# A change to a kernel

A Trainium2 kernel in raw Bass. Each change is traced through the code before it is run; then its result is given, and at the end why.

## The inputs

From the reference program:

~~~python
D_MODEL = 2048
BATCH = 1
SEQ = 256
DEPTH = 1
GRID_W = 64
D_MIX = D_MODEL
NH_A = 4
DH_A = D_MIX // 2 // NH_A
W_A = NH_A * DH_A
NH_B = 8
DH_B = (D_MIX - W_A) // NH_B
W_B = NH_B * DH_B
CHUNK = 64
WIN_ROWS_MAX = 8
WIN_COLS = 16
D_FF = ((8 * D_MODEL // 3 + 255) // 256) * 256
CONV_W = 3
N_MOD = 6
N_GATES = 4 * NH_A
IN_SIZES = (W_A, W_A, W_A, W_A, N_GATES, W_B, W_B, W_B)
IN_COLS = sum(IN_SIZES)
IN_SPLITS = tuple(int(s) for s in np.cumsum(IN_SIZES)[:-1])
EPS = 1e-6
HEAD_DIM = 64
A_Q_HEADS = 16
A_KV_HEADS = 4
A_GROUP = A_Q_HEADS // A_KV_HEADS
WINDOW = 128
B_HEADS = 16
BLOCK = 128
D_FF_2 = ((8 * D_MODEL // 3 + 255) // 256) * 256
A_Q_W = A_Q_HEADS * HEAD_DIM
A_KV_W = A_KV_HEADS * HEAD_DIM
B_W = B_HEADS * HEAD_DIM
IN_SPLITS_2 = (A_Q_W, A_KV_W, A_KV_W, B_W, B_W, B_W, D_MODEL, D_MODEL)
IN_WIDTH = sum(IN_SPLITS_2)
IN_OFFSETS = tuple(int(o) for o in np.cumsum(IN_SPLITS_2)[:-1])
_drawn_inputs = setup_inputs
def setup_inputs(seed=0):
    out = dict(first_inputs(seed))
    for name, value in second_inputs(seed + 1).items():
        if name != "x":
            out[name + "_2"] = value
    return out
def setup_inputs(seed=0):
    import zlib
    import numpy as np
    out = dict(_drawn_inputs(seed))
    spreads = {}
    factors = {'g_norm1': 7.778,
     'g_head_a': 8.0,
     'rpb': 8.0,
     'g_norm2': 7.418,
     'conv_b': 8.0,
     'norm_mix_g_2': 5.243,
     'sink_logits_2': 20.412,
     'norm_ffn_g_2': 4.088,
     'norm_final_g_2': 7.626}
    for name, (base, spread) in spreads.items():
        noise = np.random.default_rng([zlib.crc32(name.encode()), seed]).standard_normal(out[name].shape)
        drawn = base * np.exp(spread * noise) if base else spread * noise
        out[name] = __import__('jax').numpy.asarray(drawn.astype(out[name].dtype))
    for name, factor in factors.items():
        out[name] = (out[name] * factor).astype(out[name].dtype)
    return out
~~~

## The kernel

This version passes the check below. Parts that the changes do not touch are left out, as marked.

~~~python
from contextlib import ExitStack
import concourse.bass as bass
from concourse import mybir
F32 = mybir.dt.float32
F32R = mybir.dt.float32r
I32 = mybir.dt.int32
U16 = mybir.dt.uint16
ALU = mybir.AluOpType
ACT = mybir.ActivationFunctionType
AX_X = mybir.AxisListType.X
P = 128
S = 256
ST = S // P
CW = 512
KB = 2
RING = 4
# ... lines 17 to 20 left out
class Gemm:
# ... lines 22 to 29 left out
    def block(self, i, e, j):
        return self.block0 + e * self.nb + j + i * (2 * self.nb)
    def kt(self, j):
        return self.k0 + (j + self.rot) % self.nb * KB
    def slot(self, e, j):
        return (e * self.nb + j) % RING
# ... lines 36 to 41 left out
    def bank(self, e):
        return (self.chunk0 + e) % 2
    def col(self, i, e):
        return self.col0 + e * self.col_e + i * self.col_i
def walk(eng, chunks, step, cut=0, peel=False):
    step(0, 0, True)
    pairs = (chunks - 1) // 2
# ... lines 49 to 69 left out
def two_blocks(nc, x, c, w_ada, b_ada, g_norm1, w_in, b_gates, g_head_a, rpb, w_out, g_norm2, w_up,
# ... lines 71 to 73 left out
    DT = D // P
# ... lines 75 to 78 left out
    WA = HA * DA
# ... lines 80 to 96 left out
        last = gemms[-1] if gemms else None
# ... lines 98 to 102 left out
    g_in_a0 = gemm(w_in, 3 * WA // CW, kts=HK1)
# ... lines 104 to 118 left out
    def sb(name, shape, dt=F32, scope=ctx):
        return scope.enter_context(nc.sbuf_tensor(name, shape, dt))
    def sem(name):
        return ctx.enter_context(nc.semaphore(name))
    with ctx:
# ... lines 124 to 131 left out
        w_hi = sb("w_hi", [P, RING, KB, CW], F32R)
        w_lo = sb("w_lo", [P, RING, KB, CW], F32R)
        xres = sb("xres", [P, ST, D])
        h_hi = sb("h_hi", [P, DT, S], F32R)
        h_lo = sb("h_lo", [P, DT, S], F32R)
# ... lines 137 to 142 left out
        ones = sb("ones", [P, P])
# ... lines 144 to 146 left out
        mod = sb("mod", [P, 4, DT])
# ... lines 148 to 176 left out
        hf = gate2[:, 0:1024].rearrange("p (b a s) -> p b a s", b=2, a=2)
# ... lines 178 to 241 left out
        gp = [ctx.enter_context(nc.psum_tensor(f"gp{i}", [P, ST, CW], F32)) for i in range(2)]
        tp = ctx.enter_context(nc.psum_tensor("tp", [P, 4, CW], F32))
        raw_landed = [sem(f"raw_landed{i}") for i in range(RING)]
        hi_ready = sem("hi_ready")
        lo_ready = sem("lo_ready")
        block_used = sem("block_used")
# ... lines 248 to 264 left out
        mod_ready = sem("mod_ready")
# ... lines 266 to 268 left out
        const_ready = sem("const_ready")
# ... lines 270 to 285 left out
        xt_ready = sem("xt_ready")
        h_full = sem("h_full")
# ... lines 288 to 290 left out
        h_high = sem("h_high")
# ... lines 292 to 411 left out
        HB_NORM0, HB_ML, HB_NORM1, HB_NORM2 = 0, NP8, NP8 + 4, 2 * NP8 + 4
# ... lines 413 to 434 left out
        SW = carve(7424, 64).rearrange("p (b a n) -> p b a n", b=2, a=4)
# ... lines 436 to 461 left out
        block = ctx.enter_context(nc.Block())
        @block.sync
        def _(sp):
            def load(g, i, e, j):
                b = g.block(i, e, j)
                if not isinstance(b, int) or b >= RING:
                    sp.wait_ge(lo_ready, b - (RING - 1))
# ... lines 469 to 471 left out
            def prime(g):
                for j in range(RING):
                    load(g, 0, 0, j)
# ... lines 475 to 506 left out
            def stream(g, nxt=None, each=None):
                def step(i, e, first):
                    for j in range(g.nb):
                        if not (first and j < RING):
                            load(g, i, e, j)
                        if each:
                            each(i, e, j, first)
                (walk_unrolled if each else walk)(sp, g.chunks, step)
                if nxt:
                    prime(nxt)
# ... lines 517 to 560 left out
        def _(pool):
# ... lines 562 to 571 left out
            nc.gpsimd.memset(ones[:, :], 1.0).then_inc(const_ready, 1)
# ... lines 573 to 582 left out
            nc.gpsimd.affine_select(out=mask_b[:, P:S], in_=mask_b[:, P:S], compare_op=ALU.is_ge, fill=NEG,
                                    base=0, pattern=[[-1, P]], channel_multiplier=1
                                    ).then_inc(const_ready, 1)
# ... lines 586 to 612 left out
            def add_x(g, buf, c_):
                for t in range(ST):
                    pool.wait_ge(drained[t], g.chunk0 + c_ + 1)
                    xs = xres[:, t, c_ * CW:(c_ + 1) * CW]
                    nc.gpsimd.tensor_tensor(xs, xs, buf[:, c_ % 2, t, :], ALU.add).then_inc(x_final, 1)
            pool.wait_ge(mod_ready, 2)
# ... lines 619 to 665 left out
            for h in range(HS):
# ... lines 667 to 669 left out
                nc.gpsimd.tensor_scalar(TB[:, h % 2], ND, slope, None, ALU.mult).then_inc(sw_bias, 1)
# ... lines 671 to 678 left out
            def step_b(i, e, first):
                for t in range(ST):
                    pool.wait_ge(drained[t], g_brb.chunk(i, e) + 1)
                    m = gates2[:, t, bass.ds(g_brb.col(i, e), CW)]
                    nc.gpsimd.tensor_tensor(m, m, gates2[:, t, bass.ds(D + g_brb.col(i, e), CW)],
                                            ALU.add).then_inc(merged, 1)
# ... lines 685 to 689 left out
        @block.scalar
        def _(act):
            link = chain(act_chain, act)
            def split(g, i, e, j):
                b, s = g.block(i, e, j), g.slot(e, j)
                act.wait_ge(raw_landed[s], 16 * (g.turn(i, e, j) + 1))
                if not isinstance(b, int) or b >= RING:
                    act.wait_ge(block_used, b - (RING - 1))
                nc.scalar.copy(w_hi[:, s], raw[:, s]).then_inc(hi_ready, 1)
            def prime(g, js=range(RING)):
                for j in js:
                    split(g, 0, 0, j)
            def stream(g, drain, side=None, each=None, nxt=None, tail=None, unrolled=False, peel=False,
                       ahead=RING):
                def step(i, e, first):
                    for j in range(g.nb):
                        if not (first and j < ahead):
                            split(g, i, e, j)
                        if j == RING - 1 and not first:
                            drain(i if e else i - 1, 1 - e)
                        if each:
                            each(i, e, j, first)
                    if side and not first and e == 0:
                        side(i - 1)
                if unrolled:
                    walk_unrolled(act, g.chunks, step)
                else:
                    walk(act, g.chunks, step, peel=peel)
                if nxt:
                    prime(nxt, range(RING - 1 if tail else RING))
                if tail:
                    chunk_done(g, (g.chunks - 1) // 2, (g.chunks - 1) % 2)
                    tail()
                    prime(nxt, (RING - 1,))
                drain((g.chunks - 1) // 2, (g.chunks - 1) % 2)
            def chunk_done(g, i, e):
                act.wait_ge(block_used, g.done(i, e))
            def drain_proj(g, dst, col0):
                def drain(i, e):
                    chunk_done(g, i, e)
                    nc.scalar.copy(dst[:, 0, bass.ds(col0 + i * 2 * CW + e * CW, CW)], gp[g.bank(e)][:, 0, :]
# ... lines 731 to 740 left out
                    nc.scalar.activation(junk[:, :], xres[:, t, c * CW:(c + 1) * CW], ACT.Square,
                                         accum_out=ssq[:, t, c:c + 1]).then_inc(sq_ready, 1)
            def root(n):
                act.wait_ge(ms_ready, n + 1)
                nc.scalar.activation(stat[:, 4:6], stat[:, 2:4], ACT.Sqrt).then_inc(rms_ready, 1)
            def added(g, c, done0):
                return lambda t: act.wait_ge(x_final, done0 + ST * c + t + 1)
            def drained_to(g, c):
                return lambda t: act.wait_ge(drained[t], g.chunk0 + c + 1)
            def high_affine(kps):
# ... lines 751 to 756 stand in the diff
                        kt = 2 * kp + a
                        last = nc.scalar.activation(hf[:, kp % 2, a], tp[:, kp % 4, a * S:(a + 1) * S],
                                                    ACT.Identity, bias=mod[:, 0, kt:kt + 1],
                                                    scale=mod[:, 1, kt:kt + 1])
                    last.then_inc(h_full, 1)
                    act.wait_ge(h_full, kp + 1)
                    nc.scalar.copy(h_hi[:, 2 * kp:2 * kp + 2, :], hf[:, kp % 2]).then_inc(h_high, 1)
            def high(g, full0, src, shift):
                for kp in range(NP8):
                    if kp == HAND:
                        split(g, 0, 0, RING)
                    act.wait_ge(h_full, full0 + kp + 1)
                    if kp < RAW0:
                        nc.scalar.copy(h_hi[:, 2 * kp:2 * kp + 2, :], src[:, kp % 2]).then_inc(h_high, 1)
# ... lines 771 to 774 left out
                        continue
                    for a in range(2):
                        kt = 2 * kp + a
                        last = nc.scalar.activation(h_hi[:, kt, :], src[:, kp % 2, a], ACT.Identity,
                                                    bias=shift[:, kt:kt + 1])
                    last.then_inc(h_high, 1)
            def high_direct(base, kps, dst, scale=None):
                for kp in kps:
                    act.wait_ge(xt_ready, base + kp + 1)
                    src = tp[:, kp % 4, :].rearrange("p (a s) -> p a s", a=2)
                    if scale is None:
                        last = nc.scalar.copy(dst[:, 2 * kp:2 * kp + 2, :], src)
                    else:
                        for a in range(2):
                            kt = 2 * kp + a
                            last = nc.scalar.activation(dst[:, kt, :], src[:, a], ACT.Identity,
                                                        scale=scale[:, kt:kt + 1])
                    last.then_inc(h_high, 1)
# ... lines 793 to 806 left out
            rows(0, VC["gfin"], g_final)
            rows(1, 0, conv_w[0, 0])
            rows(1, FT, conv_w[0, 1])
            rows(2, 0, conv_w[0, 2])
            rows(2, FT, conv_b[0])
            act.wait_ge(vec_t, 1)
            nc.scalar.copy(vcol[:, 0, :], tp[:, 0, 0:104]).then_inc(vec_ready, 1)
            nc.scalar.copy(vcol[:, 1:3, 0:2 * FT], tp[:, 1:3, 0:2 * FT]).then_inc(vec_ready, 1)
            act.preload_act_table(ACT.Sqrt)
            for c_ in range(4):
                square(0, c_, lambda t: act.wait_ge(x_landed[t], 16))
# ... lines 818 to 828 stand in the diff
                for t in range(ST):
                    c_ = 2 * i + e
                    nc.scalar.copy(first_proj(c_, t), as_proj(c_, gp[g_in_a0.bank(e)][:, t, :])
                                   ).then_inc(drained[t], 1)
            for c_ in range(g_in_a0.chunks):
                for j in range(g_in_a0.nb):
                    if c_:
                        split(g_in_a0, c_ // 2, c_ % 2, j)
                    if c_ and j == 3:
                        drain_half((c_ - 1) // 2, (c_ - 1) % 2)
            prime(g_in_a1, (0, 1))
# ... lines 840 to 842 left out
            prime(g_in_a1, (2,))
            high_affine((6,))
            prime(g_in_a1, (3,))
            drain_half((g_in_a0.chunks - 1) // 2, (g_in_a0.chunks - 1) % 2)
# ... lines 847 to 855 left out
            stream(g_in_a1, no_drain, each=in_a1_each, nxt=g_in_b, unrolled=True)
# ... lines 857 to 863 left out
            def bias(n):
# ... lines 865 to 872 left out
            def mlstm(k):
                if k == 1:
                    act.wait_ge(gt_ready, 1)
                    link(nc.scalar.activation(ga_t[:, 0:2, :], fg, ACT.Abs))
                    link(nc.scalar.activation(ga_t[:, 0:2, :], ga_t[:, 0:2, :], ACT.Exp, scale=-1.0))
                    nc.scalar.activation(ga_t[:, 0:2, :], ga_t[:, 0:2, :], ACT.Ln, bias=1.0).then_inc(gl_ln, 1)
                if k == 4:
                    act.wait_ge(gm_ready, 1)
                    nc.scalar.activation(fg, fg, ACT.Exp, scale=-1.0).then_inc(em_ready, 1)
# ... lines 882 to 886 left out
                if k in BIAS_AT:
                    bias(BIAS_AT.index(k))
# ... lines 889 to 900 left out
                if part == 2:
                    act.wait_ge(ml_arg, h + 1)
                    act.wait_ge(gc_ready, 1)
                    for a, n, t, q in ((0, 256, 0, 0), (256, 128, 1, 0), (384, 128, 0, 2), (512, 256, 1, 2)):
                        nc.scalar.activation(ml_e[:, a:a + n], ml_e[:, a:a + n], ACT.Exp,
                                             bias=gcol[:, t, q, h:h + 1]).then_inc(ml_exp, 1)
# ... lines 907 to 918 left out
            stream(g_in_b, drain_proj(g_in_b, proj, QB0), each=at(g_in_b, mlstm), nxt=g_in_o, unrolled=True)
            def neighbours(k):
# ... lines 921 to 927 left out
                if 0 <= n < HB:
                    act.wait_ge(na_max, n + 1)
                    for t in range(ST):
                        nc.scalar.activation(na_sc[:, n % 2, t], na_sc[:, n % 2, t], ACT.Exp,
                                             bias=nst[:, n % 2, 0, t:t + 1],
# ... lines 933 to 951 left out
            def na_high():
                act.wait_ge(na_stored, HB)
                act.wait_ge(block_used, g_in_o.block0 + HB + 4)
# ... lines 955 to 971 left out
            stream(g_in_o, drain_o, each=at(g_in_o, neighbours), nxt=g_out, unrolled=True)
# ... lines 973 to 998 left out
            def drain_u(i, e):
                if e == 0:
                    chunk_done(g_up, i, e)
                    for t in range(ST):
                        act.wait_ge(drained[t], g_up.chunk(i, e))
                        nc.scalar.copy(u_planes(i, t), bank_planes(g_up.bank(e), t)).then_inc(drained[t], 1)
# ... lines 1005 to 1050 left out
            def scaled_drain(g, dst, rows):
                def drain(i, e):
# ... lines 1053 to 1055 left out
                    nc.scalar.activation(dst[:, 0, bass.ds(i * 2 * CW + e * CW, CW)], gp[g.bank(e)][:, 0, :],
                                         ACT.Identity, scale=rows[:, 0:1]).then_inc(drained[0], 1)
# ... lines 1058 to 1069 left out
            def mixers(k):
# ... lines 1071 to 1075 left out
                if SW0 <= k < SK0:
# ... lines 1077 to 1083 left out
                    if h < HS:
# ... lines 1085 to 1087 left out
                        for t, (a, n) in enumerate(((0, P), (P, S))):
                            nc.scalar.activation(SC[:, h % 2, a:a + n], SC[:, h % 2, a:a + n], ACT.Exp,
                                                 bias=SW[:, h % 2, 1, t:t + 1],
                                                 accum_out=SW[:, h % 2, 2, t:t + 1])
                        nc.scalar.activation(SW[:, h % 2, 3, 0:2], SW[:, h % 2, 1, 0:2], ACT.Exp,
                                             bias=sink[:, h:h + 1]).then_inc(sw_exp, 1)
# ... lines 1094 to 1105 left out
                if SK1 <= k < SK_END:
# ... lines 1107 to 1113 left out
                    if h < HS and h % 2 == 0:
# ... lines 1115 to 1123 left out
                        for u in range(2):
                            nc.scalar.activation(LL[:, u], LL[:, u], ACT.Ln, bias=1.0).then_inc(sk_l, 1)
# ... lines 1126 to 1134 left out
            def mixed_high(kps=range(4, NP8)):
                act.wait_ge(o2_out, HS if kps[-1] >= 4 else HS // 2)
                for kp in kps:
                    nc.scalar.copy(h_hi[:, 2 * kp:2 * kp + 2, :], mixer_out(kp)).then_inc(o2_hi, 1)
            mixers_at = at(g_in2b, mixers)
            def in2b_each(i, e, j, first):
                mixers_at(i, e, j, first)
                if 2 * i + e == g_in2b.chunks - 1 and j >= 4:
                    act.wait_ge(block_used, g_in2b.block(i, e, j - 4) + 1)
                    mixed_high((j - 4,))
            stream(g_in2b, scaled_drain(g_in2b, gates2, rows2), each=in2b_each, nxt=g_bra,
                   tail=mixed_high, unrolled=True)
# ... lines 1147 to 1167 left out
            high_direct(HB_NORM3, (6, 7), h_hi, gain3)
# ... lines 1169 to 1172 left out
            def drain_gate(i, e):
                if e == 0:
                    chunk_done(g_up2, i, e)
                    for t in range(ST):
                        act.wait_ge(drained[t], g_up2.chunk(i, e))
                        act.wait_ge(rows_ready, 2)
                        nc.scalar.activation(ff[:, 0, t, :], gp[g_up2.bank(e)][:, t, :], ACT.Silu,
                                             scale=rstd[:, 4, t:t + 1]).then_inc(drained[t], 1)
# ... lines 1181 to 1196 left out
            stream(g_up2, drain_gate, side=swiglu_side, each=up2_each, nxt=g_down2)
# ... lines 1198 to 1210 left out
            def scaled(t, c0, c1, q):
                xs = xres[:, t, c0:c1]
                nc.scalar.activation(xs, xs, ACT.Identity, scale=rstd[:, 5, t:t + 1]).then_inc(half_out[q], 1)
# ... lines 1214 to 1222 left out
            last_root(0)
            act.wait_ge(final_rstd, 1)
            act.wait_ge(gained, ST * 3)
            scaled(0, 0, D // 2, 0)
            last_square(1)
            last_root(1)
            act.wait_ge(final_rstd, 2)
            scaled(1, 0, D // 2, 2)
            act.wait_ge(half_out[2], 1)
            act.dma_start(out[0, P:S, 0:D // 2], xres[:, 1, 0:D // 2]).then_inc(out_landed, 16)
# ... lines 1233 to 1239 stand in the diff
                    o = gp[g.bank(e)][:, t, :]
# ... lines 1241 to 1259 stand in the diff
                            each(i, e, j, first)
                    if by_rows:
                        pe.wait_ge(lo_ready, g.block(i, e, g.nb - 1) + 1)
                        for t in range(ST):
                            for j in (g.nb - 2, g.nb - 1):
                                for k in range(KB):
                                    last = products(e, j, k, t)
                                if t == 1:
                                    last.then_inc(block_used, 1)
                            if t == 0:
                                last.then_inc(first_rows, 1)
                (walk_unrolled if unrolled else walk)(pe, g.chunks, step)
            def h_pairs(base):
                return lambda j: pe.wait_ge(h_ready, base + j + 1)
            def transpose_x(n, kps, full0):
                pe.wait_ge(diag_ready, ST * (n + 1))
                for kp in kps:
                    if kp >= 4:
                        pe.wait_ge(h_full, full0 + kp - 3)
                    for a in range(2):
                        kt = 2 * kp + a
                        for t in range(ST):
                            last = mm(tp[:, kp % 4, a * S + t * P:a * S + (t + 1) * P],
                                      xres[:, t, kt * P:(kt + 1) * P], diag[:, t, :], start=True, stop=True)
                    last.then_inc(xt_ready, 1)
            def transpose_raw(kps):
                for kp in kps:
                    if kp == 3:
                        pe.wait_ge(rrow_ready, 1)
                    if kp >= 4:
                        pe.wait_ge(h_full, NP8 + kp - 3)
                    for a in range(2):
                        kt = 2 * kp + a
                        for t in range(ST):
                            last = nc.tensor.transpose(tp[:, kp % 4, a * S + t * P:a * S + (t + 1) * P],
                                                       xres[:, t, kt * P:(kt + 1) * P], ident[:, :])
                    last.then_inc(xt_ready, 1)
# ... lines 1297 to 1299 left out
            def transpose_in(base, kps, src, col0, ready=None):
                for kp in kps:
                    if kp >= 4:
                        pe.wait_ge(h_ready, base + kp - 3)
                    for a in range(2):
                        kt = 2 * kp + a
                        for t in range(ST):
                            if ready:
                                ready(t)
                            last = nc.tensor.transpose(tp[:, kp % 4, a * S + t * P:a * S + (t + 1) * P],
                                                       src[:, t, col0 + kt * P:col0 + (kt + 1) * P], ident[:, :])
                    last.then_inc(xt_ready, 1)
            def sum_rows():
                for u in range(2):
                    for m in range(4):
                        last = mm(tp[32 * m:32 * m + 32, 3, :], pick[:, 2 * DT - 1 - u:4 * DT - 1 - u],
# ... lines 1316 to 1323 left out
            def sum_broadcast(src, bank):
                for q in range(4):
                    last = mm(bank(q), ones[:, :], src[:, q * CW:(q + 1) * CW],
# ... lines 1327 to 1330 left out
            def shift_bias(half):
                mm(tp[:, 3, 0:DT].rearrange("p (u k) -> p u k", u=2), brow,
                   ident[0:2 * DT, 0:2 * DT].rearrange("p (u k) -> p u k", u=2)[:, :, half * HK1:(half + 1) * HK1],
                   start=True, stop=False)
            def shift_product(n):
                pe.wait_ge(ada1_landed[n % 4], 16 * (n // 4 + 1))
                for m in range(2):
                    last = mm(gp[1][32 * m:32 * m + 32, 0, :], c_pad[:, n, :],
                              ada1[1][:, n % 4, m * CW:(m + 1) * CW], start=n == 0, stop=n == DT - 1)
                last.then_inc(sh_used, 1)
            def scale_rows(dst, half):
                pe.wait_ge(sc_summed, DT * (half + 1))
                for m in range(2):
                    last = mm(dst[64 + 32 * m:96 + 32 * m], pick[:, 2 * DT - 1:4 * DT - 1],
                              ada_sum[:, half, m * CW:(m + 1) * CW], start=True, stop=True)
                return last
            def shift_rows(dst, half):
                pe.wait_ge(sh_summed, DT * (half + 1) - len(SH_PE))
                for m in range(2):
                    mm(dst[32 * m:32 * m + 32], pick[:, 2 * DT - 1:4 * DT - 1],
                       ada_sum[:, 2 + half, m * CW:(m + 1) * CW], start=True, stop=True)
            def columns(half):
                pe.wait_ge(row_ready, half + 1)
                for q in range(4):
                    last = mm(tp[:, 3, q:q + 13:4], half_rows[:, q * P:(q + 1) * P], ident[:, 0:97:32],
                              start=False, stop=q == 3)
                last.then_inc(mod_sum, 1)
            pe.wait_ge(ident_ready, 1)
            pe.wait_ge(c_landed, 16)
            nc.tensor.transpose(tp[:, 3, 0:DT], vrows[0:DT, 0, :], ident[0:DT, 0:DT]).then_inc(c_t, 1)
            pe.wait_ge(b_landed, 16)
# ... lines 1362 to 1369 stand in the diff
                        last = nc.tensor.transpose(tp[:, m, 0:r], vrows[0:r, m, :], ident[0:r, 0:r])
                    last.then_inc(vec_t, 1)
                if n in (11, 12, 13):
                    pe.wait_ge(vec_ready, 2)
# ... lines 1374 to 1382 stand in the diff
                    transpose_x(0, (4, 5, 6), 0)
                if b == g_in_a0.chunks * g_in_a0.nb - 3:
                    pe.wait_ge(h_full, 4)
                    shift_rows(tp[:, 3, :], 1)
                    scale_rows(tp[:, 3, :], 1).then_inc(row_summed, 1)
                if b == g_in_a0.chunks * g_in_a0.nb - 2:
# ... lines 1389 to 1395 stand in the diff
                    transpose_x(0, (7,), 0)
            stream(g_in_a1, h_hi, h_lo, 0, h_pairs(HB_NORM0 + NP8 // 2), each=in_a1_each, unrolled=True)
            def mlstm(k):
                if k == 0:
                    pe.wait_ge(wg_split, 1)
                    for kt in range(DT):
                        o = tp[:, 0, 0:S]
                        mm(o, wg_hi[:, kt, :], h_hi[:, kt, :], start=kt == 0, stop=False)
                        mm(o, wg_hi[:, kt, :], h_lo[:, kt, :], start=False, stop=False)
                        last = mm(o, wg_lo[:, kt, :], h_hi[:, kt, :], start=False, stop=kt == DT - 1)
# ... lines 1406 to 1430 left out
                if part == 2:
# ... lines 1432 to 1438 left out
                    for n in range(2):
                        mm(tp[:, 2, :], sel_one[:, h, :], m_rows[n][:, :], start=n == 0, stop=n == 1)
                    pe.wait_ge(ml_tq, 2 * h + 2)
                    for t in range(ST):
                        for d in range(2):
                            last = mm(tp[:, 3, t * S:(t + 1) * S], ml_qk[:, 1, d, t * P:(t + 1) * P],
                                      ml_qk[:, 0, d, :], start=d == 0, stop=d == 1)
                    last.then_inc(ml_s, 1)
                if part == 5:
# ... lines 1448 to 1450 left out
                    for (t, q), parts in terms.items():
                        for m, (a, ks) in enumerate(parts):
                            last = mm(tp[:, 2 * t + q, 0:DA + 1], ml_e[:, a:a + P], v1[:, ks, h, :],
                                      start=m == 0, stop=m == len(parts) - 1)
# ... lines 1455 to 1457 left out
            stream(g_in_b, h_hi, h_lo, 0, lambda j: None, each=at(g_in_b, mlstm), unrolled=True)
            def neighbours(k):
# ... lines 1460 to 1475 left out
                if 0 <= n < HB:
# ... lines 1477 to 1479 left out
                    for t in range(ST):
                        last = mm(tp[:, 1, t * S:(t + 1) * S], na_qk[:, n % 2, 0, t * P:(t + 1) * P],
# ... lines 1482 to 1521 left out
            pe.wait_ge(mod_ready, 4)
# ... lines 1523 to 1528 left out
            pe.wait_ge(mod_ready, 5)
# ... lines 1530 to 1545 left out
            def down_each(i, e, j, first):
# ... lines 1547 to 1549 left out
                if first and j == 16:
                    pe.wait_ge(mod_ready, 7)
# ... lines 1552 to 1650 left out
            stream(g_bra, h_hi, h_lo, 0, lambda j: pe.wait_ge(o2_lo, j + 1))
# ... lines 1652 to 1657 left out
            stream(g_brb, h_hi, h_lo, WA // P, lambda j: pe.wait_ge(o2_lo, g_bra.nb + j + 1), each=merge_each)
# ... lines 1659 to 1667 left out
            stream(g_down2, a_hi, a_lo, 0, lambda j: pe.wait_ge(ff_lo, g_up.chunks // 2 + j // 2 + 1),
                   rows_end=True, unrolled=True)
        @block.vector
        def _(dve):
            link = chain(dve_chain, dve)
            V = nc.vector
            def split(g, i, e, j):
                s = g.slot(e, j)
                dve.wait_ge(hi_ready, g.block(i, e, j) + 1)
                V.tensor_tensor(w_lo[:, s], raw[:, s], w_hi[:, s].bitcast(F32), ALU.subtract
                                ).then_inc(lo_ready, 1)
            def prime(g, js=range(RING)):
                for j in js:
                    split(g, 0, 0, j)
            def stream(g, drain, side=None, each=None, before=None, nxt=None, tail=None, early=None,
                       unrolled=False, peel=False, ahead=RING, drain_first=False, hold_last=False):
                def step(i, e, first, extra=False):
                    for j in range(g.nb):
                        if before:
                            before(i, e, j, first)
                        if not (first and j < ahead):
                            split(g, i, e, j)
                        if j == RING - 1 and not first:
                            drain(i if e else i - 1, 1 - e)
                        if each:
                            each(i, e, j, first)
                        if early and (first or extra):
                            early(i, e, j, first)
                    if side and not first and e == 0:
                        side(i - 1)
                if unrolled:
                    walk_unrolled(dve, g.chunks, step)
                else:
                    walk(dve, g.chunks, step, CUT if early else 0, peel)
                if nxt:
                    prime(nxt, range(RING - 2 if hold_last else RING - 1 if tail or drain_first else RING))
                if tail:
                    tail()
                    prime(nxt, (RING - 1,))
                drain((g.chunks - 1) // 2, (g.chunks - 1) % 2)
                if drain_first:
                    prime(nxt, (RING - 1,))
            def chunk_done(g, i, e):
                dve.wait_ge(block_used, g.done(i, e))
# ... lines 1712 to 1719 left out
            def norm_stats(n, meanwhile=None):
                dve.wait_ge(sq_ready, 4 * ST * (n + 1))
                link(V.tensor_reduce(stat[:, 0:2], ssq[:, :, :], AX_X, ALU.add))
                V.tensor_scalar(stat[:, 2:4], stat[:, 0:2], 1.0 / D, EPS, ALU.mult, ALU.add
# ... lines 1724 to 1728 left out
            def make_diag(n):
                for t in range(ST):
                    V.tensor_scalar(diag[:, t, :], ident[:, :], rstd[:, n, t:t + 1], None, ALU.mult
                                    ).then_inc(diag_ready, 1)
            def handover(g, full0, base, buf, scale, shift):
                def low(kp):
                    dve.wait_ge(h_high, base + kp + 1)
                    sl = slice(2 * kp, 2 * kp + 2)
                    if kp < RAW0:
                        V.tensor_tensor(h_lo[:, sl, :], buf[:, kp % 2], h_hi[:, sl, :].bitcast(F32), ALU.subtract
                                        ).then_inc(h_ready, 1)
                        return
                    for a in range(2):
                        kt = 2 * kp + a
                        last = V.scalar_tensor_tensor(h_lo[:, kt, :], buf[:, kp % 2, a], shift[:, kt:kt + 1],
                                                      h_hi[:, kt, :].bitcast(F32), ALU.add, ALU.subtract)
                    last.then_inc(h_ready, 1)
                for kp in range(NP8):
                    if kp == RAW0:
                        dve.wait_ge(rrow_ready, 1)
                    dve.wait_ge(xt_ready, base + kp + 1)
                    if kp >= 2:
                        dve.wait_ge(h_ready, base + kp - 1)
                    for a in range(2):
                        kt = 2 * kp + a
                        o, src = buf[:, kp % 2, a], tp[:, kp % 4, a * S:(a + 1) * S]
                        if kp < RAW0:
                            last = V.tensor_scalar(o, src, scale[:, kt:kt + 1], shift[:, kt:kt + 1],
                                                   ALU.mult, ALU.add)
                        else:
                            last = V.scalar_tensor_tensor(o, src, scale[:, kt:kt + 1], rrow, ALU.mult, ALU.mult)
                    last.then_inc(h_full, 1)
# ... lines 1761 to 1767 left out
            def low_direct(base, kps, hi, lo, scale=None):
                for kp in kps:
                    dve.wait_ge(h_high, base + kp + 1)
                    src = tp[:, kp % 4, :].rearrange("p (a s) -> p a s", a=2)
                    sl = slice(2 * kp, 2 * kp + 2)
                    if scale is None:
                        last = V.tensor_tensor(lo[:, sl, :], src, hi[:, sl, :].bitcast(F32), ALU.subtract)
                    else:
                        for a in range(2):
                            kt = 2 * kp + a
                            last = V.scalar_tensor_tensor(lo[:, kt, :], src[:, a], scale[:, kt:kt + 1],
                                                          hi[:, kt, :].bitcast(F32), ALU.mult, ALU.subtract)
                    last.then_inc(h_ready, 1)
            def mod_columns(which, g):
# ... lines 1782 to 1784 left out
                V.tensor_copy(split4(mod[:, 2 * which, :]), sums[:, 0])
                link(V.scalar_tensor_tensor(split4(mod[:, 2 * which + 1, :]), sums[:, 1], 1.0,
                                            split4(vcol[:, 0, VC[g]:VC[g] + DT]), ALU.add, ALU.mult))
            def add_ada(a, ring, k, dst):
                V.scalar_tensor_tensor(dst, ring, c_act[:, bass.ds(k, 1)], dst, ALU.mult, ALU.add
                                       ).then_inc(ada_summed, 1)
            def weigh(n, which):
# ... lines 1792 to 1797 left out
                if k == 0:
                    ins = V.tensor_scalar(dst, ring, col, None, ALU.mult)
                else:
                    dve.wait_ge(done, before)
                    ins = V.scalar_tensor_tensor(dst, ring, col, dst, ALU.mult, ALU.add)
                ins.then_inc(done, 1)
            def mod_half(half):
                sl = slice(half * HK1, (half + 1) * HK1)
                dve.wait_ge(mod_sum, half + 1)
                V.tensor_copy(mod[:, 0, sl], tp[:, 3, 0:HK1])
                V.scalar_tensor_tensor(mod[:, 1, sl], tp[:, 3, HK1:2 * HK1], 1.0,
                                       vcol[:, 0, VC["g1"] + half * HK1:VC["g1"] + (half + 1) * HK1],
                                       ALU.add, ALU.mult).then_inc(mod_ready, 1)
            def low_half(kp):
                dve.wait_ge(h_high, HB_NORM0 + kp + 1)
                sl = slice(2 * kp, 2 * kp + 2)
                V.tensor_tensor(h_lo[:, sl, :], hf[:, kp % 2], h_hi[:, sl, :].bitcast(F32), ALU.subtract
                                ).then_inc(h_ready, 1)
            dve.wait_ge(silu_ready, 1)
            dve.wait_ge(cpad_clear, 1)
            V.tensor_copy(c_pad[:, :, 0], c_act[:, :]).then_inc(cpad_ready, 1)
            for n in range(DT):
                weigh(n, 1)
                if n == 8:
                    dve.wait_ge(vec_ready, 1)
                    gfin = vcol[:, 0, VC["gfin"]:VC["gfin"] + DT]
                    link(V.tensor_tensor(gfin, gfin, vcol[:, 0, VC["mixg"]:VC["mixg"] + DT], ALU.mult))
                    dve.wait_ge(ident_ready, 1)
                    norm_stats(0)
                    make_diag(0)
# ... lines 1828 to 1840 stand in the diff
                    c_ = b // g_in_a0.nb
                    split(g_in_a0, c_ // 2, c_ % 2, b % g_in_a0.nb)
                for _ in range(halves_adds(b)):
                    weigh(*late.pop(0))
            prime(g_in_a1, (0, 1))
            mod_half(1)
            low_half(4)
            low_half(5)
            prime(g_in_a1, (2,))
            low_half(6)
            prime(g_in_a1, (3,))
# ... lines 1852 to 1872 left out
            def drain_rest(i, e):
                chunk_done(g_in_a1, i, e)
                c_ = 2 * i + e
                for t in range(ST):
                    dve.wait_ge(drained[t], g_in_a1.chunk0 + c_)
                    o = first_proj(c_, t)
                    V.tensor_tensor(o, as_proj(c_, gp[g_in_a1.bank(e)][:, t, :]), o, ALU.add
                                    ).then_inc(drained[t], 1)
            stream(g_in_a1, drain_rest, each=in_a1_each, nxt=g_in_b, unrolled=True)
# ... lines 1882 to 1889 left out
            def mlstm_before(k):
                if k == 1:
# ... lines 1892 to 1895 left out
                    for y in range(4):
                        last = V.tensor_scalar(GTR[:, y, :], GTR[:, y, :], bg[:, y:y + 1], None, ALU.add)
# ... lines 1898 to 1908 left out
            def mlstm_after(k):
                if k == 2:
                    dve.wait_ge(gl_ln, 1)
                    link(V.scalar_tensor_tensor(fg, fg, 0.0, ga_t[:, 0:2, :], ALU.min, ALU.subtract))
                    V.tensor_tensor_scan(bf, GTR[:, 1, :], GTR[:, 1, :], 0.0, ALU.add, ALU.bypass)
                    link(V.tensor_tensor_scan(bb[:, ::-1], GTR[:, 3, ::-1], GTR[:, 3, ::-1], 0.0, ALU.add,
                                              ALU.bypass))
                    link(V.tensor_tensor(ig, ig, ga_t[:, 0:2, :], ALU.subtract))
                if k == 3:
# ... lines 1918 to 1920 left out
                    V.tensor_tensor(fg, ga_t[:, 0:2, :], ga_t[:, 2:4, :], ALU.add).then_inc(gm_ready, 1)
# ... lines 1922 to 1930 left out
                if k >= ML0 and h < HA and part == 2:
                    for m, (a, n, t, t0) in enumerate(((0, S, 0, 0), (S, P, 1, P), (S + P, P, 0, 0),
                                                       (2 * S, S, 1, 0))):
                        dve.wait_ge(ml_exp, 4 * h + m + 1)
                        V.tensor_tensor(ml_e[:, a:a + n], ml_e[:, a:a + n], tp[:, 3, t * S + t0:t * S + t0 + n],
                                        ALU.mult).then_inc(ml_p, 1)
                if k >= ML0 and h < HA and part == 5:
# ... lines 1938 to 1941 left out
                    for t in range(ST):
                        last = V.tensor_scalar(proj[:, t, h * DA:(h + 1) * DA], tp[:, 2 * t, 0:DA],
                                               hcol[:, 0, 2 * t:2 * t + 1], None, ALU.mult)
# ... lines 1945 to 1960 left out
            stream(g_in_b, drain_proj(g_in_b, proj, QB0), each=in_b_each, before=at(g_in_b, mlstm_before),
                   nxt=g_in_o, drain_first=True, unrolled=True)
# ... lines 1963 to 2019 left out
            stream(g_in_o, drain_o, each=in_o_each, before=at(g_in_o, neighbours_before), nxt=g_out,
                   drain_first=True, unrolled=True)
            def drain_gated(g, gate, buf, done0):
                def drain(i, e):
# ... lines 2024 to 2032 left out
                    for t in range(ST):
                        if own and t:
                            chunk_done(g, i, e)
                        V.tensor_tensor(buf[:, e, t, :], gp[g.bank(e)][:, t, :], gate[:, bass.ds(g.col(i, e), CW)],
                                        ALU.mult).then_inc(drained[t], 1)
                        if own:
                            dve.wait_ge(drained[t], g.chunk0 + c_ + 1)
                            xs = xres[:, t, bass.ds(g.col(i, e), CW)]
                            V.tensor_tensor(xs, xs, buf[:, e, t, :], ALU.add).then_inc(x_final, 1)
                return drain
            def spread(dst, b0):
                for b in range(2):
                    V.tensor_copy(dst[:, b * 2 * CW:(b + 1) * 2 * CW],
                                  tp[:, 2 * b:2 * b + 2, :].rearrange("p t n -> p (t n)")).then_inc(mod_ready, 1)
                dve.wait_ge(mod_ready, b0 + 2)
# ... lines 2048 to 2062 left out
            stream(g_out, drain_out, each=out_each, nxt=g_up, unrolled=True, hold_last=True)
# ... lines 2064 to 2067 left out
            V.memset(stat[:, 9:10], 0.0).then_inc(mod_ready, 1)
            handover(g_up, NP8, HB_NORM1, hf_ff, mod[:, 3, :], mod[:, 2, :])
            def drain_g(i, e):
                if e == 1:
                    chunk_done(g_up, i, e)
                    for t in range(ST):
                        dve.wait_ge(drained[t], g_up.chunk(i, e))
                        V.tensor_copy(g_planes(t), bank_planes(g_up.bank(e), t)).then_inc(drained[t], 1)
# ... lines 2076 to 2081 left out
            def conv(i, half):
# ... lines 2083 to 2089 left out
                for f in fs:
                    dve.wait_ge(ff_conv, i * 12 + (n0 + f % 2 + 1))
                    V.scalar_tensor_tensor(g4[:, f, 1:S], gt[:, f, 0:S - 1], col(1, 0, f), g4[:, f, 1:S],
                                           ALU.mult, ALU.add).then_inc(ff_conv, 1)
                for f in fs:
                    dve.wait_ge(ff_conv, i * 12 + (n0 + f % 2 + 3))
                    V.scalar_tensor_tensor(g4[:, f, 0:S - 1], gt[:, f, 1:S], col(2, 0, f), g4[:, f, 0:S - 1],
                                           ALU.mult, ALU.add).then_inc(ff_conv, 1)
# ... lines 2098 to 2110 left out
            def times_u(i):
                dve.wait_ge(ff_act, i + 1)
                V.tensor_tensor(gt, g4, a_raw[:, bass.ds(i * 4, 4), :], ALU.mult).then_inc(ff_mul, 1)
# ... lines 2114 to 2165 left out
            def between(i, e, j, first):
                if first and j == 4:
                    norm_stats(2)
                if first and j in (5, 6):
# ... lines 2170 to 2172 left out
                    V.scalar_tensor_tensor(xres[:, t, :], xres[:, t, :], rstd[:, 2, t:t + 1], gate2[:, :],
                                           ALU.mult, ALU.mult).then_inc(gain_used, 1)
# ... lines 2175 to 2178 left out
            def scaled_drain(g, dst, rows):
                def drain(i, e):
# ... lines 2181 to 2183 left out
                    V.tensor_scalar(dst[:, 1, bass.ds(i * 2 * CW + e * CW, CW)], gp[g.bank(e)][:, 1, :],
                                    rows[:, 1:2], None, ALU.mult).then_inc(drained[1], 1)
# ... lines 2186 to 2257 left out
            def drain_branch(g, col0):
                def drain(i, e):
                    chunk_done(g, i, e)
                    for t in range(ST):
                        dve.wait_ge(sig_ready, i * 2 * ST + (ST * (g.chunk0 - g_bra.chunk0 + e) + t + 1))
                        gate = gates2[:, t, bass.ds(col0 + g.col(i, e), CW)]
                        V.tensor_tensor(gate, gp[g.bank(e)][:, t, :], gate, ALU.mult).then_inc(drained[t], 1)
# ... lines 2265 to 2272 left out
            def drain_add(g):
                def drain(i, e):
                    chunk_done(g, i, e)
                    for t in range(ST):
                        xs = xres[:, t, bass.ds(g.col(i, e), CW)]
                        V.tensor_tensor(xs, gp[g.bank(e)][:, t, :], xs, ALU.add).then_inc(drained[t], 1)
# ... lines 2279 to 2285 left out
            def drain_up(i, e):
                if e == 1:
                    chunk_done(g_up2, i, e)
                    for t in range(ST):
                        dve.wait_ge(drained[t], g_up2.chunk(i, 0) + 1)
                        V.scalar_tensor_tensor(ff[:, 1, t, :], gp[g_up2.bank(e)][:, t, :], rstd[:, 4, t:t + 1],
                                               ff[:, 0, t, :], ALU.mult, ALU.mult).then_inc(drained[t], 1)
# ... lines 2293 to 2310 left out
            stream(g_up2, drain_up, side=swiglu_side, each=up2_each, nxt=g_down2)
            def gain(c_):
                for t in range(ST):
                    dve.wait_ge(sq_ready, 4 * ST * 5 + ST * c_ + t + 1)
                    xs = xres[:, t, c_ * CW:(c_ + 1) * CW]
                    V.tensor_tensor(xs, xs, gate2[:, c_ * CW:(c_ + 1) * CW], ALU.mult).then_inc(gained, 1)
# ... lines 2317 to 2328 left out
            def drain_last(t):
                xs = xres[:, t, 3 * CW:D]
                V.tensor_tensor(xs, gp[g_down2.bank(1)][:, t, :], xs, ALU.add).then_inc(drained[t], 1)
# ... lines 2332 to 2339 left out
            def last_scaled(t):
# ... lines 2341 to 2345 left out
                V.tensor_scalar(xs, xs, rstd[:, 5, t:t + 1], None, ALU.mult).then_inc(half_out[2 * t + 1], 1)
# ... lines 2347 to 2360 left out
            stream(g_down2, drain_down2, each=gain_each, unrolled=True)
# ... lines 2362 to 2382 left out
~~~

## The check

Each version is built for the chip and then run in the instruction-level simulator with its race detector on. The run must end, and the outputs must be finite and agree with the reference within bounds. A version can fail by a data race, a semaphore race, a deadlock, NaN or inf, wrong values, a read of memory that it has not written, or a refusal by the build. The simulator fills memory that was never written with NaN and refuses most reads of bytes that still belong to an earlier tile. The race detector takes semaphore waits and drains, with what follows from them, as order. Queue order serves between TensorE's matmuls and transposes, except in the row-tile case below; on another engine it does not order a compute instruction's write after an earlier compute instruction's read, whatever the distance. It also counts as data races, when nothing orders them, two engines on one PSUM bank and 32-partition quadrant, reads included; two matmuls from different row tiles of one tiling mode into one bank and quadrant; and two Pool instructions in which different Q7 cores both read or both write the same 16 partitions, the cores being counted from each operand's start partition. A wait on an engine's compute instruction covers its earlier compute instructions. Most reads of SBUF or PSUM bytes last written under another tensor's name are refused, padding included.

## Change 1, to the kernel above

~~~diff
--- before.py
+++ after.py
@@ -751,6 +751,15 @@
                 for kp in kps:
                     act.wait_ge(mod_ready, kp // 4 + 1)
                     act.wait_ge(xt_ready, HB_NORM0 + kp + 1)
+                    if kp == 0:
+                        for kt in range(2):
+                            last = nc.scalar.activation(h_hi[:, kt, :], tp[:, 0, kt * S:(kt + 1) * S],
+                                                        ACT.Identity, bias=mod[:, 0, kt:kt + 1],
+                                                        scale=mod[:, 1, kt:kt + 1])
+                        last.then_inc(h_high, 1)
+                        continue
+                    if kp == 1:
+                        act.wait_ge(h_full, 1)
                     if kp >= 2:
                         act.wait_ge(h_ready, HB_NORM0 + kp - 1)
                     for a in range(2):
@@ -818,11 +827,11 @@
             root(0)
             act.wait_ge(row_summed, 1)
             nc.scalar.copy(half_rows, gp[1][:, 0, :]).then_inc(row_ready, 1)
-            prime(g_in_a0, (0, 1))
+            prime(g_in_a0, (0,))
             high_affine((0,))
-            prime(g_in_a0, (2,))
+            prime(g_in_a0, (1,))
             high_affine((1,))
-            prime(g_in_a0, (3,))
+            prime(g_in_a0, (2, 3))
             high_affine((2, 3))
             def drain_half(i, e):
                 chunk_done(g_in_a0, i, e)
@@ -1233,7 +1242,7 @@
         @block.tensor
         def _(pe):
             mm = nc.tensor.matmul
-            def stream(g, hi, lo, kt0, ready, side=None, each=None, unrolled=False, rows_end=False):
+            def stream(g, hi, lo, kt0, ready, side=None, each=None, unrolled=False, rows_end=False, by_part=None):
                 def products(e, j, k, t):
                     s, kt, n = g.slot(e, j), g.kt(j) + k, j * KB + k
                     ps = slice(t * P, (t + 1) * P)
@@ -1241,19 +1250,39 @@
                     mm(o, hi[:, kt0 + kt, ps], w_hi[:, s, k, :], start=n == 0, stop=False)
                     mm(o, hi[:, kt0 + kt, ps], w_lo[:, s, k, :], start=False, stop=False)
                     return mm(o, lo[:, kt0 + kt, ps], w_hi[:, s, k, :], start=False, stop=n == g.kts - 1)
+                def parts(e, j):
+                    s, kt = g.slot(e, j), g.kt(j)
+                    pairs = [(k, t) for k in range(KB) for t in range(ST)]
+                    pe.wait_ge(hi_ready, g.block(0, e, j) + 1)
+                    pe.wait_ge(h_high, by_part + j + 1)
+                    for k, t in pairs:
+                        mm(gp[g.bank(e)][:, t, :], hi[:, kt0 + kt + k, t * P:(t + 1) * P], w_hi[:, s, k, :],
+                           start=j * KB + k == 0, stop=False)
+                    pe.wait_ge(lo_ready, g.block(0, e, j) + 1)
+                    for k, t in pairs:
+                        mm(gp[g.bank(e)][:, t, :], hi[:, kt0 + kt + k, t * P:(t + 1) * P], w_lo[:, s, k, :],
+                           start=False, stop=False)
+                    ready(j)
+                    for k, t in pairs:
+                        last = mm(gp[g.bank(e)][:, t, :], lo[:, kt0 + kt + k, t * P:(t + 1) * P], w_hi[:, s, k, :],
+                                  start=False, stop=False)
+                    last.then_inc(block_used, 1)
                 def step(i, e, first):
                     if not (first and g.chunk0 < 2):
                         for t in range(ST):
                             pe.wait_ge(drained[t], g.chunk(i, e) - 1)
                     by_rows = rows_end and 2 * i + e == g.chunks - 1
                     for j in range(g.nb - 2 if by_rows else g.nb):
-                        pe.wait_ge(lo_ready, g.block(i, e, j) + 1)
-                        if first:
-                            ready(j)
-                        for k in range(KB):
-                            for t in range(ST):
-                                last = products(e, j, k, t)
-                        last.then_inc(block_used, 1)
+                        if by_part is not None and first and j < 2:
+                            parts(e, j)
+                        else:
+                            pe.wait_ge(lo_ready, g.block(i, e, j) + 1)
+                            if first:
+                                ready(j)
+                            for k in range(KB):
+                                for t in range(ST):
+                                    last = products(e, j, k, t)
+                            last.then_inc(block_used, 1)
                         if side and e == 0 and not first and j == 2:
                             side(i - 1)
                         if each:
@@ -1362,8 +1391,14 @@
             pe.wait_ge(silu_ready, 1)
             shift_bias(0)
             pe.wait_ge(cpad_ready, 1)
+            def keep_busy(n):
+                for _ in range(n):
+                    mm(gp[0][:, 0, 0:P], ones[:, :], ones[:, :], start=True, stop=True)
             for n in SH_PE:
                 shift_product(n)
+                if n in (13, 14):
+                    pe.wait_ge(const_ready, 1)
+                    keep_busy(4)
                 if n == 5:
                     pe.wait_ge(vec_landed, 10 * 16)
                     for m, r in enumerate((104, 2 * FT, 2 * FT)):
@@ -1374,9 +1409,12 @@
                     transpose_x(0, (n - 11,), 0)
             pe.wait_ge(const_ready, 1)
             scale_rows(gp[1][:, 0, :], 0).then_inc(row_summed, 1)
+            keep_busy(3)
             columns(0)
+            keep_busy(2)
             pe.wait_ge(mod_ready, 1)
             transpose_x(0, (3,), 0)
+            keep_busy(2)
             def in_a0_each(i, e, j, first):
                 b = (2 * i + e) * g_in_a0.nb + j
                 if b == 5:
@@ -1389,7 +1427,7 @@
                     pe.wait_ge(row_ready, 2)
                     shift_bias(1)
                     columns(1)
-            stream(g_in_a0, h_hi, h_lo, 0, h_pairs(HB_NORM0), each=in_a0_each, unrolled=True)
+            stream(g_in_a0, h_hi, h_lo, 0, h_pairs(HB_NORM0), each=in_a0_each, unrolled=True, by_part=HB_NORM0)
             def in_a1_each(i, e, j, first):
                 if first and j == 0:
                     pe.wait_ge(mod_ready, 2)
@@ -1828,13 +1866,21 @@
                 if n not in SH_PE:
                     weigh(n, 0)
             late = [(q // 2, 1 - q % 2) for q in range(2 * DT, 4 * DT)]
+            mod_half(0)
+            dve.wait_ge(mod_ready, 1)
+            dve.wait_ge(xt_ready, HB_NORM0 + 1)
+            for kt in range(2):
+                last = V.tensor_scalar(hf[:, 0, kt], tp[:, 0, kt * S:(kt + 1) * S], mod[:, 1, kt:kt + 1],
+                                       mod[:, 0, kt:kt + 1], ALU.mult, ALU.add)
+            last.then_inc(h_full, 1)
             prime(g_in_a0, (0,))
-            mod_half(0)
-            prime(g_in_a0, (1,))
+            dve.wait_ge(h_full, 1)
             for kp in range(4):
                 low_half(kp)
-                if kp in (0, 1):
-                    prime(g_in_a0, (kp + 2,))
+                if kp == 0:
+                    prime(g_in_a0, (1,))
+                if kp == 1:
+                    prime(g_in_a0, (2, 3))
                 weigh(*late.pop(0))
             for b in range(g_in_a0.chunks * g_in_a0.nb):
                 if b >= RING:
~~~

### Trace

1. The hunks, in order.
- H1, ScalarE `high_affine`: kp 0 writes `h_hi[:, 0:2]` straight from `tp[:, 0]`, increments `h_high`, and skips its `hf` write and its `h_full` increment; kp 1 gains `act.wait_ge(h_full, 1)`.
- H2, ScalarE: `prime(g_in_a0, ...)` is regrouped as (0), (1), (2, 3); touches `w_hi`, `hi_ready`.
- H3, TensorE `stream`: new argument `by_part`.
- H4, TensorE: new `parts`, used for j 0 and 1 of the first chunk; waits on `hi_ready`, `h_high`, `lo_ready`, `h_ready`; writes `gp[g.bank(e)]`.
- H5, TensorE: `keep_busy` writes `gp[0][:, 0, 0:P]` from `ones`, at n 13 and 14.
- H6, TensorE: three more `keep_busy` calls around `columns(0)` and `transpose_x(0, (3,), 0)`.
- H7: `by_part=HB_NORM0`, which is 0.
- H8, VectorE: `mod_half(0)` moves first; a new loop reads `tp[:, 0]`, writes `hf[:, 0]`, increments `h_full`; primes are regrouped.

2. PSUM layout. `CW` is 512 fp32, 2 KiB per partition. The Trainium skill, page "PSUM — Partial Sum Buffer", gives that as one bank. `tp` is `[P, 4, CW]`, so `tp[:, 0]` is one bank. Each `gp[i]` is two banks. With `S` = 256, `tp[:, 0, 0:256]` and `tp[:, 0, 256:512]` lie in the same bank, on all 128 partitions, so in all four quadrants.

3. Writer of `tp[:, 0]`. At n = 11 TensorE waits `vec_ready >= 2` and runs `transpose_x(0, (0,), 0)`, whose last matmul does `then_inc(xt_ready, 1)`, giving 1. Both new readers wait `xt_ready >= HB_NORM0 + 1` = 1, so each is ordered after the write.

4. Readers of `tp[:, 0]` for kp 0. Before the change only ScalarE read it, into `hf`, and VectorE's `low_half(0)` read SBUF only. Now there are two readers.
- ScalarE: waits `mod_ready >= 1` (`kp // 4 + 1`) and `xt_ready >= 1`, then `nc.scalar.activation(h_hi[:, kt, :], tp[:, 0, kt * S:(kt + 1) * S], ...)` for kt 0 and 1.
- VectorE: `dve.wait_ge(mod_ready, 1)`, `dve.wait_ge(xt_ready, HB_NORM0 + 1)`, then `V.tensor_scalar(hf[:, 0, kt], tp[:, 0, kt * S:(kt + 1) * S], ...)` for kt 0 and 1.

5. Is ScalarE's read ordered after VectorE's? VectorE's loop ends in `then_inc(h_full, 1)`. ScalarE's wait on `h_full` stands under `if kp == 1`, and the kp 0 branch leaves by `continue` before it. `mod_ready` = 1 comes from the last instruction of `mod_half(0)`, which stands before the new loop, so it covers nothing in that loop. ScalarE's earlier waits in this stretch are `row_summed >= 1` and, in `split(g_in_a0, 0, 0, 0)`, `raw_landed[0]`. `row_summed` comes from `scale_rows(gp[1][:, 0, :], 0)`, which precedes `columns(0)`, which `mod_half(0)` waits on through `mod_sum`. It therefore lies upstream of VectorE's loop. No edge runs from VectorE's read to ScalarE's read.

6. Is VectorE's read ordered after ScalarE's? ScalarE's kp 0 ends in `then_inc(h_high, 1)`. VectorE first waits on `h_high` in `low_half(0)`, after the new loop. Its waits before the loop are `mod_sum >= 1`, `mod_ready >= 1` and `xt_ready >= 1`. `mod_sum` follows `row_ready` = 1, raised by the ScalarE copy into `half_rows`, which stands before `high_affine((0,))`. `prime(g_in_a0, (0,))` with its `hi_ready >= 1` wait now follows the loop, and that increment also precedes ScalarE's kp 0. No edge exists in this direction either.

7. Finding. Both engines are released by the same increment, `mod_ready` reaching 1, and both read bank `tp[:, 0]` in all quadrants. The check counts two engines on one bank and quadrant as a data race, reads included. The same PSUM page states that a ScalarE read with a VectorE read collides, whether the columns are equal or disjoint. The lack of order holds on every schedule.

8. Semaphore counts. `h_full`: VectorE gives 1, ScalarE gives 2, 3, 4 for kp 1, 2, 3. ScalarE waits `h_full >= 1` before its kp 1 work, so its increment to 2 follows VectorE's, and value 1 has a single source. The passing wait `act.wait_ge(h_full, kp + 1)` still matches: 2 at kp 1, 4 at kp 3, 8 at kp 7. `transpose_x` at kp 4 waits `h_full >= 1` before rewriting `tp[:, 0]`, which now covers only VectorE's read. ScalarE's read is covered another way: kp 4 runs at b = 5, after `parts(0, 0)` waited `h_high >= 1`, raised by the last reading activation. `h_high` still counts one per kp.

9. `hf[:, 0]` and `h_hi[:, 0:2]`. VectorE writes `hf[:, 0]`, waits `h_full >= 1`, and `low_half(0)` reads it after `h_high >= 1`, which covers `h_hi[:, 0:2]`. ScalarE rewrites `hf[:, 0]` at kp 2 after `h_ready >= 1`, raised by `low_half(0)`. `hf` is a view of `gate2`; any earlier users of those bytes would stand in lines left out. The VectorE `tensor_scalar` has one PSUM tensor input and two fp32 pointer scalars, covered by its `mod_ready` wait. That form is legal. Writing `h_hi` from an activation on `tp` is the form `high_direct` uses.

10. Deadlock? ScalarE: split 0 (`hi_ready` 1), kp 0 (`h_high` 1), split 1 (2), kp 1 needs `h_full` 1, splits 2 and 3 (4), kp 2 needs `h_ready` 1, kp 3 needs `h_ready` 2 and `xt_ready` 4. VectorE: new loop, split 0 needs `hi_ready` 1, `low_half(0)`, split 1 needs 2, `low_half(1)` needs `h_high` 2, splits 2 and 3 need 3 and 4. Each value is raised by a step that stands earlier in this merged order. TensorE raises `xt_ready` 4 after `mod_ready` 1 alone. No cycle forms.

11. `parts`. For j = 0: `hi_ready >= 1`, `h_high >= 1`, then `lo_ready >= 1`, then `ready(0)` is `h_ready >= 1`. For j = 1 all four are 2. Each operand is thus waited for before its group. `start` is true for k 0 of j 0, once per t, and t 0 and t 1 are separate banks, so neither start clears the other's bits. `stop` falls at n = `kts - 1`, in the unchanged path for j ≥ 2. `block_used` rises once per block. The mapping of `g.kt(j)` depends on `rot` and `k0`, set in lines left out.

12. `keep_busy`. `ones` is read after `const_ready >= 1`; the `memset` of `ones` is the first printed increment, with lines left out before it. The target `gp[0][:, 0, 0:P]` is a different bank from the open groups in `gp[1][:, 0]` and `tp[:, 3]`, so its `start=True` leaves them intact. No printed ScalarE or VectorE line touches `gp[0]` before `drain_half`, and the first `parts` matmul restarts the bank. These are full 128-row matmuls, in queue order with the stream's own.

13. Weighing. Counts, legality and progress close in steps 8 to 12. The fault of steps 4 to 7 is certain on every schedule and falls early, just after `mod_half(0)`. The forecast is a data race: a PSUM bank conflict between ScalarE's and VectorE's reads of `tp[:, 0]`.

Verdict before the run: it fails with a data race (chance of passing: 4 in 100).

### Result

The version failed with a data race.

~~~text
PsumBankConflict: PSUM bank conflict (core 0): DVE READ(tp) and the earlier Activation READ(tp) both use PSUM bank 4, partitions 0-31, and nothing orders them: the earlier instruction is Activation instruction #27 and engine DVE is only synchronized with Activation instructions through #25.
Prior Instruction I-2944 : ACT Activation wait:S[xt_ready]>=1 out=[dt.float32r@h_hi_set:[[4096, 128], [1, 256]]] in=[dt.float32@tp_set:[[2048, 128], [1, 256]], dt.float32@mod_set:[[64, 128], [1, 1]], dt.float32@mod_set+16:[[64, 128], [1, 1]], 0] func=ActivationFunctionType.Identity 
Current Instruction I-14498 : DVE TensorScalarPtr wait:S[xt_ready]>=1 out=[dt.float32@gate2_set:[[2048, 128], [1, 256]]] in=[dt.float32@tp_set:[[2048, 128], [1, 256]], dt.float32@mod_set+16:[[64, 128], [1, 1]], dt.float32@mod_set:[[64, 128], [1, 1]]] op0=AluOpType.mult reverse0=False op1=AluOpType.add reverse1=False apply_transpose=False is_tensor_scalar_addr=False is_scalar_tensor_tensor=False is_tensor_tensor_scan=False negate_second_output=False 
~~~

## Trying a fix

Steps 4 to 7 found this fault: Activation #27 is the kt 0 read of `tp[:, 0]`, VectorE's is the `V.tensor_scalar` into `hf`, and VectorE knows ScalarE only through #25. The repair must order one read after the other; `h_high` already marks ScalarE's last.

~~~diff
--- before.py
+++ after.py
@@ -1870,4 +1870,5 @@
             dve.wait_ge(mod_ready, 1)
             dve.wait_ge(xt_ready, HB_NORM0 + 1)
+            dve.wait_ge(h_high, HB_NORM0 + 1)
             for kt in range(2):
                 last = V.tensor_scalar(hf[:, 0, kt], tp[:, 0, kt * S:(kt + 1) * S], mod[:, 1, kt:kt + 1],
~~~

`h_high` reaches 1 only when ScalarE's second kp 0 read completes, so both VectorE reads follow both ScalarE reads. ScalarE's kp 0 needs nothing from VectorE beyond `mod_half(0)`, and kp 1 then waits for `h_full`, so no cycle forms and no count changes. The remaining risk is an unseen user of `gate2` or `gp[0]` in left-out lines, which looks small. Chance of passing: 88 in 100.

The patched version passed the check.

The run confirms that `dve.wait_ge(h_high, HB_NORM0 + 1)` closes the race and that no second fault stops the check; the patched version was not run on a chip. The patch cures the fault: it gives up the overlap of the two kp 0 reads, which one bank does not allow, and keeps every hunk. The kept `xt_ready` wait is now implied. No run tested `parts` or `keep_busy` alone.

## Why change 1 failed

The rule is the check's and agrees with the Trainium skill, page "PSUM — Partial Sum Buffer": two engines on one bank and quadrant need an order, reads included. Before the change `low_half(0)` read SBUF alone, so ScalarE was the one printed reader of this bank for kp 0.

A chip would be harmed when the reads overlap (not run): that page reports `PSUM_COLLISION` and wrong data for colliding ScalarE and VectorE reads.

The trace in hindsight. Steps 4 to 7 decided the case, and they hold.

Steps 9, 11 and 12 rested on left-out lines: earlier users of `gate2`, `rot` and `k0`, and the first increment of `const_ready`. Step 3 took `xt_ready` = 1 from the first printed increment. The patched version keeps `parts`, `keep_busy` and VectorE's `hf[:, 0]` write, so those doubts close for the simulator's check. The trace named no second fault, and the run showed none.

To carry over. When a change splits one engine's evacuation of a PSUM bank between ScalarE and VectorE, check, where the reads share a 32-partition quadrant, that some chain of waits leads from one reader's last read of the bank to the other's first. A semaphore raised by that last read, or by a later instruction whose completion covers it, can start the chain. A shared wait on the producer orders both after the write but not against each other.
